# A change to a kernel

A Trainium2 kernel in raw Bass. Each change is traced through the code before it is run; then its result is given, and at the end why.

## The inputs

From the reference program:

~~~python
D_MODEL = 2048
BATCH = 1
SEQ = 256
DEPTH = 1
DEC_BATCH = 8
DEC_SEQ = 1
PAST_LEN = 2048
PAGE_SIZE = 128
HEAD_DIM = 128
HEADS_PER_GROUP = 4
ATT_GROUPS = ((128, 1), (512, 4), (2048, 16))
N_ATT_GROUPS = len(ATT_GROUPS)
N_ATT_HEADS = N_ATT_GROUPS * HEADS_PER_GROUP
ATT_WIDTH = N_ATT_HEADS * HEAD_DIM
ATT_OUT_WIDTH = HEADS_PER_GROUP * HEAD_DIM
ATT_SCALE = HEAD_DIM ** -0.5
ROPE_THETA = 10000.0
QBLOCK = 128
SSM_WIDTH = D_MODEL // 2
SSM_GROUP = 16
SSM_GROUPS = SSM_WIDTH // SSM_GROUP
SSM_STATE = 64
D_FF = ((8 * D_MODEL // 3 + 127) // 128) * 128
IN_WIDTH = 3 * ATT_WIDTH + SSM_WIDTH + 2 * D_MODEL
RMS_EPS = 1e-6
kernel_name = "dilated_attn_s5_gated_macaron_step"
~~~

The reference program's inputs, by name, type and shape:

~~~text
x_prompt: float32 [1, 256, 2048]
x_sample: float32 [8, 1, 2048]
cache_kv_w128: float32 [1, 8, 2, 128, 4, 128]
cache_kv_w512: float32 [1, 8, 2, 512, 4, 128]
cache_kv_w2048: float32 [1, 8, 2, 2048, 4, 128]
state_ssm_re: float32 [1, 8, 64, 64]
state_ssm_im: float32 [1, 8, 64, 64]
ffn1_norm: float32 [1, 2048]
ffn1_w_gate: float32 [1, 2048, 5504]
ffn1_w_up: float32 [1, 2048, 5504]
ffn1_w_down: float32 [1, 5504, 2048]
mix_norm: float32 [1, 2048]
w_in: float32 [1, 2048, 9728]
q_norm: float32 [1, 12, 128]
k_norm: float32 [1, 12, 128]
ssm_lambda_re: float32 [1, 64, 64]
ssm_lambda_im: float32 [1, 64, 64]
ssm_log_dt: float32 [1, 64]
ssm_b_re: float32 [1, 64, 64, 16]
ssm_b_im: float32 [1, 64, 64, 16]
ssm_c_re: float32 [1, 64, 16, 64]
ssm_c_im: float32 [1, 64, 16, 64]
ssm_d: float32 [1, 1024]
glu_w: float32 [1, 1024, 1024]
glu_b: float32 [1, 1024]
w_attn_branch: float32 [1, 512, 2048]
w_ssm_branch: float32 [1, 1024, 2048]
w_out: float32 [1, 2048, 2048]
ffn2_norm: float32 [1, 2048]
ffn2_w_gate: float32 [1, 2048, 5504]
ffn2_w_up: float32 [1, 2048, 5504]
ffn2_w_down: float32 [1, 5504, 2048]
~~~

## The kernel

This version passes the check below. Parts that the changes do not touch are left out, as marked.

~~~python
import numpy as np
import concourse.bass as bass
from concourse import mybir
D = 2048
P = 128
KD = D // P
NT = 256
NS = 8
T = NT + NS
FF = 5504
HD = 128
NSLOT = 4
GROUPS = ((128, 1), (512, 4), (2048, 16))
NG = len(GROUPS)
NH = NG * NSLOT
BACK = 128
SW = 1024
SC = SW // P
NTILE = 32
STEP = 4
NB = NT // STEP
# ... lines 22 to 34 left out
MIX_PHASES = [("u", 4, 4, 1), ("q", 6, 4, 1), ("k", 6, 4, 1), ("v", 6, 4, 1), ("gates_a", 8, 4, 1),
              ("gates_b", 4, 8, 2), ("attn_branch", 2, 4, 4), ("glu", 2, 4, 2), ("ssm_branch", 4, 4, 2),
# ... lines 37 to 42 left out
LAST = ORDER[-1][0]
VEC_LOADS = (("ffn1_norm", 0, 16), ("mix_norm", 16, 16), ("ffn2_norm", 32, 16), ("q_norm", 48, 12),
             ("k_norm", 60, 12), ("glu_b", 72, 8))
V_NORM, V_HEAD, V_GLU, NV = (0, 16, 32), 48, 72, 80
# ... lines 47 to 53 stand in the diff
    past = 2048
    pos = np.concatenate([np.arange(NT), np.full(NS, past)]).astype(np.float32)
    inv = np.power(np.float32(10000.0), -np.arange(HD // 2, dtype=np.float32) * np.float32(2.0 / HD))
# ... lines 57 to 60 left out
    for first, width, base in ((0, P, C_MASK0), (P, NT, C_MASK1)):
        q, k = np.arange(first, first + P)[:, None], np.arange(width)[None, :]
        for g, (_, dil) in enumerate(GROUPS):
            ok = (k <= q) & (q - k <= BACK * dil) & ((q - k) % dil == 0)
# ... lines 65 to 68 left out
        self.name, self.iters, self.slabs, self.groups = name, iters, slabs, groups
# ... lines 70 to 78 left out
    for name, iters, slabs, groups in ORDER:
# ... lines 80 to 86 left out
def below(n, limit):
    return isinstance(n, int) and n < limit
def loop(eng, ph, body, peel=0, tail=0):
    if ph.iters - peel - tail == 1:
        peel = ph.iters - tail
    for i in range(peel):
        body(i)
    if ph.iters - tail > peel:
        with eng.Fori(peel, ph.iters - tail) as i:
            body(i)
    for i in range(ph.iters - tail, ph.iters):
        body(i)
# ... lines 99 to 105 left out
def build_layer(nc, A, O):
    f32, f32r = mybir.dt.float32, mybir.dt.float32r
    ALU, ACT, AX = mybir.AluOpType, mybir.ActivationFunctionType, mybir.AxisListType
    PH, TOTAL = plan()
    END = 229344
    top = [16512]
    def region(nbytes):
        at = top[0]
# ... lines 114 to 127 left out
    CH = 4 * KD * T
# ... lines 129 to 133 left out
    ident, mean_w, head_w, ones = (tile(n, [P, P]) for n in ("ident", "mean_w", "head_w", "ones"))
# ... lines 135 to 137 left out
    RX = region(CH)
    x_t = tile("x_t", [P, KD, T], f32, RX)
    u4, att_v, qb1 = tiles(RX, CH, ("u4", [P, NTILE, NS + NB + NS]),
                           ("att_v", [P, NSLOT, T]),
                           ("qb1", [P, NSLOT * HD]))
# ... lines 143 to 153 left out
    RT = region(5 * 8 * T)
# ... lines 155 to 159 left out
    att_hi, att_lo = tiles(RT + 8 * T, 32 * T, ("att_hi", [P, NSLOT, T], f32r), ("att_lo", [P, NSLOT, T], f32r))
# ... lines 161 to 168 left out
    RM = region(QKV)
    qk, v_tok = tiles(RM, QKV, ("qk", [P, 2 * NH, T]),
                      ("v_tok", [P, 2, NH * HD]))
    tab0, tab1, z_out, d_tmp, z_in, xs, p_tmp, sv = tiles(
        RM, QKV, ("tab0", [P, TB]), ("tab1", [P, TB]), ("z_out", [P, 2, 4 * NB]), ("d_tmp", [P, 2, 4 * NB]), ("z_in", [P, 2, 4 * NB]),
        ("xs", [P, 2, 4, NS + 1 + NB]), ("p_tmp", [P, 2, 4 * NB]), ("sv", [P, 2, 4 * NB]))
    tab = [tab0, tab1]
# ... lines 176 to 181 left out
    RV = RR + RRN - 6 * 2048
    vu = [tile(f"vu{k}", [P, NSLOT * HD], f32, RV + 2048 * k) for k in range(6)]
# ... lines 184 to 190 left out
    vec_rows, prm_rows, log_dt, x0_rows = tiles(RM, 4096, ("vec_rows", [P, P]), ("prm_rows", [P, P]), ("log_dt", [P, 2]),
                                                ("x0_rows", [P, 2, 2, P]))
    BASE2 = 4 * (2 * NTILE * NB + NTILE * NB + 2 * NTILE * NB // 2)
    pre, bb_t, ca5, kbig, ca_tmp, im_tmp, c_cur, c_t, b_tmp, d_mask = tiles(
# ... lines 195 to 197 left out
    x0_t = tile("x0_t", [P, 2, NS, NTILE])
    s_new = tile("s_new", [P, 2, NTILE, NS])
# ... lines 200 to 204 left out
    pt_dec = tile("pt_dec", [P, NG, NS * NSLOT])
# ... lines 206 to 209 left out
    pb = nc.alloc_psum_tensor("pb", [P, 4, 512], f32)
    ssm_tab = nc.dram_tensor("ssm_tab", [SC, P, TB], f32).ap()
    q_dram = nc.dram_tensor("q_dram", [NG * NS, NSLOT * HD], f32).ap()
    kv_dram = nc.dram_tensor("kv_dram", [2, NG, NS, NSLOT * HD], f32).ap()
    x_dram = nc.dram_tensor("x_dram", [P, KD * T], f32).ap()
    y_dram = nc.dram_tensor("y_dram", [2, SC, P // 2, 4 * (NS + NB)], f32).ap()
    def sems(names):
        return [nc.alloc_semaphore(n) for n in names.split()]
    slab_loaded = [nc.alloc_semaphore(f"slab_loaded{k}") for k in range(RING)]
    hi_ready, lo_ready, slab_used, evacuated = sems("hi_ready lo_ready slab_used evacuated")
    const_ready, samples_loaded, vec_loaded, vec_t, vec_ready, rows_t, x_ready = sems(
        "const_ready samples_loaded vec_loaded vec_t vec_ready rows_t x_ready")
    half_loaded, w0_hi, w0_lo, xs_t, xs_ready, xs_hi = sems("half_loaded w0_hi w0_lo xs_t xs_ready xs_hi")
    rows_loaded = [nc.alloc_semaphore(f"rows_loaded{k}") for k in range(4)]
    sq_ready, ssq_ready, ssq_zero, xhi_ready, xlo_ready = sems("sq_ready ssq_ready ssq_zero xhi_ready xlo_ready")
    mean_ready, sd_ready, rstd_ready = sems("mean_ready sd_ready rstd_ready")
    gate_ready, silu_ready, hid_ready, acthi_ready, actlo_ready = sems("gate_ready silu_ready hid_ready acthi_ready actlo_ready")
    par_loaded, dt_loaded, dt_rows, prm_t, prm_ready, dt_ready = sems("par_loaded dt_loaded dt_rows prm_t prm_ready dt_ready")
    angles_ready, trig_ready, den_ready, inv_ready, step_done = sems("angles_ready trig_ready den_ready inv_ready step_done")
# ... lines 229 to 235 stand in the diff
    heads_t, rows_ready, rows_stored, v_new_ready, samples_t, samples_ready, qk_new_ready = sems(
        "heads_t rows_ready rows_stored v_new_ready samples_t samples_ready qk_new_ready")
    ku_loaded = [nc.alloc_semaphore(f"ku_loaded{k}") for k in range(4)]
    qb_loaded = [nc.alloc_semaphore(f"qb_loaded{k}") for k in range(3)]
    vu_loaded = [nc.alloc_semaphore(f"vu_loaded{k}") for k in range(2)]
    prod_ready, sc_ready, kq_ready, ds_done, dmax_ready, dexp_ready, dec_step, diag_ready, dt_done, dec_ready = sems(
        "prod_ready sc_ready kq_ready ds_done dmax_ready dexp_ready dec_step diag_ready dt_done dec_ready")
    vs_ready, v_step, v_sum_ready, pv_done, pv_read = sems("vs_ready v_step v_sum_ready pv_done pv_read")
# ... lines 244 to 249 stand in the diff
        "y_stored yt_loaded yl_loaded gelu_ready zhi_ready zlo_ready sgl_ready shi_ready slo_ready")
    xnew_step, st_t, st_rows_ready = sems("xnew_step st_t st_rows_ready")
    att_hi_ready, att_lo_ready, sig_ready, prod_s, m_ready, x_back = sems("att_hi_ready att_lo_ready sig_ready prod_s m_ready x_back")
    yt_ready, yrow_ready, stored = sems("yt_ready yrow_ready stored")
    half_used, last_added, last_moved = sems("half_used last_added last_moved")
    def q_end(name):
        return PH[name].slab0 + PH[name].iters * PH[name].slabs
# ... lines 257 to 263 left out
    K_STORED, QK_STORED, ROWS_STORED = 48, 80, 144
    SAMPLES = NG * NS * NSLOT
    caches = [A["cache_kv_w128"][0], A["cache_kv_w512"][0], A["cache_kv_w2048"][0]]
    new_caches = [O["kv128_s"][0], O["kv512_s"][0], O["kv2048_s"][0]]
    prompt_kv = [O["kv128_p"][0, 0], O["kv512_p"][0, 0], O["kv2048_p"][0, 0]]
    UNIT_LOAD, UNIT_USE = 17, 13
    UNITS = [(g, b) for g in range(NG) for b in range(NS)]
    E0, M0 = TB_E, TB_M
    PV = 4 * (NS + NB)
    YD, YS, YW = P, P + 2 * (NS + NB), NS + NB
    def halves(ap):
        return ap.rearrange("p n (i j) -> p n i j", i=2)
    def by_parity(ap):
        return ap.rearrange("p n (j i) -> p n i j", i=2)
    def in_order(ap):
        return ap.rearrange("p (i j) -> p j i", i=2)
    H0, H1 = slice(0, NT // 2), slice(NT // 2, T // 2)
    block = nc.Block()
    with block:
        @block.sync
        def _(sync):
            n_stored = [0]
            def put(ph, i, j, src, kt=KS, mt=256):
                slot, turn, n = ph.slab(i, j)
                if not below(n, RING):
                    sync.wait_ge(lo_ready, n - (RING - 1))
                dst = raw[:, slot, 0:kt, :]
                if mt == P:
                    dst = raw[:, slot, :, :].rearrange("p a (b m) -> p (a b) m", b=2)
                src = src.rearrange("(k p) m -> p k m", p=P)
# ... lines 294 to 300 left out
            def shift(g, row, rows, times=1):
                src = caches[g][:, :, bass.ds(row + 1, rows)].rearrange("b t n h d -> (b t) n (h d)")
                dst = new_caches[g][:, :, bass.ds(row, rows)].rearrange("b t n h d -> (b t) n (h d)")
# ... lines 304 to 350 left out
            for name, col0 in (("u", UOFF), ("q", 0), ("k", NH * HD), ("v", 2 * NH * HD), ("gates_a", GOFF)):
                ph = PH[name]
                for i in range(ph.iters):
                    for j in range(4):
# ... lines 355 to 369 left out
                        if 8 <= q_slab < 32:
# ... lines 371 to 377 left out
                            for g in range(2):
                                row, at = 32 * jj + 16 * g, 64 * (jj % 2) + 16 * s
                                sync.dma_start(u4[at:at + 16, 2 * (jj // 2) + g::4, col:col + width],
                                               u_t[row:row + 16, :, part * NB:part * NB + width]).then_inc(u4_loaded, 16)
                        if 0 <= v_slab - UNIT_LOAD < len(UNITS):
# ... lines 383 to 390 left out
                            dil = GROUPS[g][1]
                            src = caches[g][b, 0].rearrange("(m r) h d -> m r (h d)", r=dil)[:, 0, :]
                            sync.dma_start(ku[n % 4][:], src).then_inc(ku_loaded[n % 4], 16)
                            if n >= 3:
                                sync.wait_ge(prod_ready, n - 2)
# ... lines 396 to 398 left out
            def store_y(k):
                sync.wait_ge(y_read, k + 1)
                for p in range(2):
                    sync.dma_start(y_dram[p, bass.ds(k, 1)].rearrange("o r (a c) -> (o r) a c", a=4),
                                   u4[64 * p:64 * p + 64, bass.ds(4 * k, 4), 0:NS + NB]).then_inc(y_stored, 16)
            def load_y(half, m):
                jj, g = m // 2, m % 2
                if m == 0:
                    sync.wait_ge(y_stored, 128 * half + 128)
# ... lines 408 to 448 stand in the diff
                    if g == 3:
                        store_y(6 + i)
            loop(sync, PH["attn_branch"], attn_branch, 2)
# ... lines 452 to 457 left out
            loop(sync, PH["glu"], glu, 2)
# ... lines 459 to 474 left out
        def _(act):
            def split_hi(ph, i, j):
                slot, turn, n = ph.slab(i, j)
# ... lines 478 to 513 left out
            def ssm_params(i, j):
                if i == 2 and j == 2:
                    act.wait_ge(prm_t, 1)
                    act.activation(vec[:, KD:NV], pb[:, 1, P + KD:P + NV], ACT.Copy).then_inc(prm_ready, 1)
                    act.activation(prm[:], pb[:, 1, 0:P], ACT.Copy).then_inc(prm_ready, 1)
                    act.activation(x0_t[:].rearrange("p a b t -> p (a b t)"), pb[:, 2, :], ACT.Copy).then_inc(prm_ready, 1)
# ... lines 520 to 525 left out
            def store_table(i, j):
                def row(i, c0, c1):
                    return ssm_tab[bass.ds(i, 1), :, c0:c1].rearrange("o p c -> (o p) c")
                if j == 1 and not below(i, 1):
                    act.wait_ge(kbig_ready, i)
# ... lines 531 to 541 stand in the diff
                for nm in names:
                    ph = PH[nm]
                    if nm.startswith("down"):
# ... lines 545 to 552 left out
                        loop(act, ph, down, ph.iters if nm == LAST else 0)
                        continue
                    w = 1 if nm.startswith("single") else 2
                    half = ph.slabs // 2
                    def up(i):
                        h, tile0 = HID0[nm] + i, 10 if w == 1 else 2 * i
                        for j in range(ph.slabs):
# ... lines 560 to 578 left out
                            if nm == "up01" and j == 4:
# ... lines 580 to 584 left out
                                for g in range(2):
                                    at = slice(64 * g, 64 * g + 64)
# ... lines 587 to 612 left out
            def head_rows(x, j):
                for e in turned_pairs(x):
                    if j == turned_at(e):
                        c0 = 256 * (e % 2)
# ... lines 617 to 638 left out
            def attention(i, j):
# ... lines 640 to 648 left out
                if i % 2 == 1 and j == 1:
                    act.wait_ge(p_t, h + 1)
                    act.activation(probs_t[:, 0:8], pb[:, 0:2, :].rearrange("p a (b c) -> p (a b) c", b=4), ACT.Copy)
                    act.activation(probs_t[:, 8], pb[:, 2, 0:P], ACT.Copy).then_inc(pt_ready, 1)
                if i % 2 == 1 and j == 3:
                    act.wait_ge(att_done, h + 1)
                    act.activation(att_v[:, h, 0:NT], pb[:, 3, 0:NT], ACT.Copy).then_inc(att_read, 1)
                if i == 7 and j == 0:
                    act.wait_ge(att_read, 3)
                    act.wait_ge(sc_ready, len(UNITS))
                    act.wait_ge(prod_ready, len(UNITS))
                    act.activation(halves(att_hi[:, 0:3])[:, :, :, H0], by_parity(att_v[:, 0:3, 0:NT]), ACT.Copy).then_inc(att_hi_ready, 1)
                if i == 5 and j == 0:
# ... lines 662 to 707 stand in the diff
                act.activation(gates[:, bass.ds(c, 2), :], gates[:, bass.ds(c, 2), :], ACT.Sigmoid).then_inc(sig_ready, 1)
            def vec_load(k, sem):
                name, row, rows = VEC_LOADS[k]
                src = A[name][0]
                if len(src.shape) == 1:
                    src = src.rearrange("(r c) -> r c", c=P)
                act.dma_start(vec_rows[row:row + rows, :], src).then_inc(sem, 16)
            def more_loads(c):
                if c == 2:
                    act.dma_start(log_dt[64:96, :], A["ssm_log_dt"][0].rearrange("(t g) -> t g", g=2)).then_inc(dt_loaded, 16)
                    for row, name in ((0, "ssm_lambda_re"), (32, "ssm_lambda_im")):
                        act.dma_start(prm_rows[row:row + 32, :], A[name][0].rearrange("(t g) s -> t (g s)", g=2)).then_inc(par_loaded, 16)
                if c in (3, 4):
                    for t in (2 * c - 6, 2 * c - 5):
                        for g in range(2):
                            src = A["ssm_d"][0].rearrange("(k t g c) -> t g k c", k=SC, t=4, g=2)[t, g]
                            act.dma_start(prm_rows[96 + SC * g:96 + SC * g + SC, 32 * t:32 * t + 32].rearrange("k (a c) -> k a c", a=2),
                                          src[:, None, :].to_broadcast([SC, 2, 16])).then_inc(par_loaded, 16)
                if c in (5, 6):
                    ri, name = c - 5, ("state_ssm_re", "state_ssm_im")[c - 5]
                    act.dma_start(x0_rows[:, ri], A[name][0].rearrange("(k b) (t g) s -> (b t) k (g s)", k=2, g=2)).then_inc(par_loaded, 16)
                if 3 <= c < 8:
# ... lines 730 to 736 stand in the diff
            first_hi(0)
            act.wait_ge(half_loaded, 16)
# ... lines 739 to 764 left out
            for i in range(2):
                for g in range(4):
# ... lines 767 to 773 left out
                    if i == 1 and g in (1, 3):
# ... lines 775 to 780 left out
                        half = slice(4 * n, 4 * n + 4)
# ... lines 782 to 832 left out
        def _(dve):
# ... lines 834 to 1037 left out
            def decode(i, j):
# ... lines 1039 to 1050 left out
                if (i, j) == (6, 3):
# ... lines 1052 to 1056 left out
                    dstep(dve.tensor_tensor(att_new[:, 0], att_new[:, 0], att_new[:, 1], ALU.add))
                    dve.tensor_tensor(att_new[:, 0], att_new[:, 0], att_new[:, 2], ALU.add).then_inc(dec_ready, 1)
            def add_values(k):
                dve.wait_ge(pv_done, k + 1)
                dve.tensor_tensor(att_v[:, :, bass.ds(NT + k, 1)], pb[:, 0, PV:PV + NSLOT, None],
                                  att_new[:, 0, bass.ds(NSLOT * k, NSLOT), None], ALU.add).then_inc(pv_read, 1)
            def read_y(k):
                y = u4[:, bass.ds(4 * k, 4), 0:YW].rearrange("p (h g) c -> p h g c", g=2)
                dve.wait_ge(xr_ready, k + 1)
                dve.wait_ge(xi_ready, k + 1)
                dve.tensor_copy(x_fin[:, :, bass.ds(4 * k, 4)], xs[:, :, :, NS + NB])
# ... lines 1068 to 1130 stand in the diff
            dve.memset(mean_w[:], 1.0 / D).then_inc(const_ready, 1)
            dve.wait_ge(vec_t, 1)
            dve.tensor_copy(vec[:, 0:KD], pb[:, 3, 0:KD]).then_inc(vec_ready, 1)
# ... lines 1134 to 1249 left out
        def _(pe):
# ... lines 1251 to 1492 left out
            def decode(i, j):
                if (i, j) == (4, 2):
                    pe.wait_ge(sc_ready, len(UNITS))
                    pe.wait_ge(kq_ready, 1)
                    pe.wait_ge(att_read, 2)
                    for g in range(NG):
                        pe.transpose(pb[0:32, 3, g * P:(g + 1) * P], sc_dec[:, g].rearrange("p b h -> p (b h)"), ident[:])
                    for g in range(NG):
                        ins = pe.matmul(pb[0:32, 3, NG * P + g:NG * P + g + 1], kq[:, g].rearrange("p b h -> p (b h)"), ones[:, 0:1],
                                        start=True, stop=True)
                    ins.then_inc(ds_done, 1)
                if (i, j) == (6, 2):
                    pe.wait_ge(diag_ready, 1)
                    pe.wait_ge(att_read, 3)
                    for g in range(NG):
                        pe.transpose(pb[:, 3, g * 32:(g + 1) * 32], dec_p[:, g * P:(g + 1) * P], ident[0:32, 0:32])
                    pe.matmul(pb[:, 3, P:P + 96], ones[0:32, :], dec_diag[:].rearrange("p a b -> p (a b)"),
# ... lines 1510 to 1517 stand in the diff
                        ins = pe.matmul(pb[64 * a:64 * a + 64, 2 + half, YD + g * YW:YD + (g + 1) * YW], tab[h][at, c0:c0 + 64],
                                        u4[at, bass.ds(4 * k + 2 * a + g, 1), 0:YW], start=True, stop=True)
# ... lines 1520 to 1528 stand in the diff
                            t = 2 * a + half
                            at, c0 = slice(64 * g, 64 * g + 64), TB_C + (2 * t + ri) * 64
# ... lines 1531 to 1569 stand in the diff
            pe.wait_ge(const_ready, 2)
            keep_warm(8)
# ... lines 1572 to 1642 left out
        def _(pool):
# ... lines 1644 to 1657 left out
            def parameters():
# ... lines 1659 to 1712 left out
                step(pool.tensor_copy(em_tab[:, 2], scr[:, 19, :, None].to_broadcast([P, NTILE, NB])))
# ... lines 1714 to 1719 left out
                while n < NB:
                    if 2 * n == NB:
                        pool.wait_ge(slab_used, PH["down00"].slab0 + 2)
                    ur, ui = (scr[:, k, :, None].to_broadcast([P, NTILE, n]) for k in u)
                    cmul(em_tab[:, 0, :, n:2 * n], em_tab[:, 1, :, n:2 * n], em_tab[:, 0, :, 0:n], em_tab[:, 1, :, 0:n], ur, ui,
                         ctmp[:, 0, :, 0:n], ctmp[:, 1, :, 0:n])
# ... lines 1726 to 1732 stand in the diff
                step(pool.memset(kbig[:], 0.0))
                for t in range(4):
                    step(pool.tensor_copy(d_mask[32 * t:32 * t + 32, :], ident[32 * t:32 * t + 32, 32 * t:32 * t + 32]))
                return step
            def half_b(i, step):
# ... lines 1738 to 1741 left out
                for ri, (x, y, op) in enumerate((((0, 0), (1, 1), ALU.subtract), ((0, 1), (1, 0), ALU.add))):
# ... lines 1743 to 1790 left out
            def store_prompt(kv, g):
                pool.wait_ge(rows_ready, 6 * kv + 2 * g + 2)
                src = v_tok[:, :, g * 512:(g + 1) * 512] if kv else k_rows
                dst = prompt_kv[g][kv].rearrange("n h d -> n (h d)")
# ... lines 1795 to 1810 left out
            pool.dma_start(q_dram.rearrange("r (h d) -> (r h) d", h=NSLOT), s_rows[0:SAMPLES, 0:HD]).then_inc(rows_stored, 16)
            pool.dma_start(kv_dram[0].rearrange("g b (h d) -> (g b h) d", h=NSLOT), s_rows[0:SAMPLES, HD:2 * HD]).then_inc(rows_stored, 16)
            for n in range(len(UNITS)):
# ... lines 1814 to 1817 left out
            pool.dma_start(kv_dram[1].rearrange("g b (h d) -> (g b h) d", h=NSLOT), s_rows[0:SAMPLES, 2 * HD:3 * HD]).then_inc(rows_stored, 16)
            q_s = qk[:, 0:NH, NT:T].rearrange("p (g h) b -> p g b h", g=NG)
            k_s = qk[:, NH:2 * NH, NT:T].rearrange("p (g h) b -> p g b h", g=NG)
            pool.tensor_tensor(kq[:], q_s, k_s, ALU.mult).then_inc(kq_ready, 1)
# ... lines 1822 to 1837 stand in the diff
                    pool.tensor_tensor(p_tmp[:, 1], sv[:, 1], E[:, 1], ALU.mult).then_inc(zr_step, 1)
                    pool.wait_ge(zr_step, 4 * k + 2)
                    pool.tensor_tensor(z_in[:, 0], p_tmp[:, 0], p_tmp[:, 1], ALU.add).then_inc(zr_ready, 1)
                    pool.wait_ge(scan_ready, 2 * k + 2)
                    pool.tensor_tensor(p_tmp[:, 0], z_out[:, 0], E[:, 0], ALU.mult).then_inc(zr_step, 1)
# ... lines 1843 to 1852 stand in the diff
                for g in range(2):
                    row, at = 32 * jj + 16 * g, 64 * (jj // 2)
                    pool.dma_start(ys_v[row:row + 16], u4[at:at + 16, 2 * (jj % 2) + g::4, 0:NS]).then_inc(yl_loaded, 16)
            pool.wait_ge(pv_done, NS)
# ... lines 1857 to 1859 left out
            for ri, (x, y, op) in enumerate(((0, 1, ALU.subtract), (1, 0, ALU.add))):
                step(pool.tensor_tensor(tmp[0], ar, x0_t[:, x], ALU.mult))
                step(pool.tensor_tensor(tmp[1], ai, x0_t[:, y], ALU.mult))
# ... lines 1863 to 1895 left out
~~~

## The check

Each version is built for the chip and then run in the instruction-level simulator with its race detector on. The run must end, and the outputs must be finite and agree with the reference within bounds. A version can fail by a data race, a semaphore race, a deadlock, NaN or inf, wrong values, a read of memory that it has not written, or a refusal by the build. The simulator fills memory that was never written with NaN and refuses most reads of bytes that still belong to an earlier tile.

## Change 1, to the kernel above

~~~diff
--- before.py
+++ after.py
@@ -47,7 +47,7 @@
 C_COS, C_SIN, C_MASK0 = 0, T, 2 * T
 C_MASK1 = C_MASK0 + NG * P
 NC = C_MASK1 + NG * NT
-TB_B, TB_C, TB_K, TB_E, TB_M, TB = 0, 512, 1024, 1280, 1792, 2048
+TB_B, TB_K, TB_E, TB_M, TB_C, TB = 0, 512, 768, 1280, 1536, 2048
 MAGIC = 1.5 * 2.0 ** 23
 TWO_PI = (6.28125, 0.0019350051879882812, 3.0199157663e-07)
 def shape_constants():
@@ -229,7 +229,7 @@
     tab_stored, e_stored, b_loaded, pre_ready, bb_done, bbt_ready, ca_ready, ca_im_ready, k_done, kbig_ready = sems(
         "tab_stored e_stored b_loaded pre_ready bb_done bbt_ready ca_ready ca_im_ready k_done kbig_ready")
     ca_step, k_step = sems("ca_step k_step")
-    d_zero, lags_open = sems("d_zero lags_open")
+    lags_open, = sems("lags_open")
     u_ready, u4_zero, u4_loaded, spilled, const_loaded = sems("u_ready u4_zero u4_loaded spilled const_loaded")
     head_sq, stat_done, head_sd_ready, head_inv, head_r_ready, t1_ready, rot_ready, cos_ready, qk_ready = sems(
         "head_sq stat_done head_sd_ready head_inv head_r_ready t1_ready rot_ready cos_ready qk_ready")
@@ -244,6 +244,7 @@
     s_done, sm_ready, sm_step, nmax_ready, exp_ready, inv_sum, pn_ready, p_t, pt_ready, att_done, att_read = sems(
         "s_done sm_ready sm_step nmax_ready exp_ready inv_sum pn_ready p_t pt_ready att_done att_read")
     tab_loaded = [nc.alloc_semaphore(f"tab_loaded{k}") for k in range(2)]
+    out_tab_loaded = nc.alloc_semaphore("out_tab_loaded")
     xs_zero, su_done, sv_ready, zr_ready, zi_step, zr_step, scan_ready, xi_ready, xr_ready, y_done, y_read = sems(
         "xs_zero su_done sv_ready zr_ready zi_step zr_step scan_ready xi_ready xr_ready y_done y_read")
     y_stored, yt_loaded, yl_loaded, gelu_ready, zhi_ready, zlo_ready, sgl_ready, shi_ready, slo_ready = sems(
@@ -408,41 +409,58 @@
                 row, t = 32 * jj + 16 * g, 2 * (jj % 2) + g
                 src = y_dram[jj // 2, 4 * half:4 * half + 4].rearrange("k (s c) (a n) -> c (k s) a n", s=STEP, a=4)[:, :, t, NS:NS + NB]
                 sync.dma_start(yt_v[row:row + 16, 4 * half:4 * half + 4, :].rearrange("c k (s n) -> c (k s) n", s=STEP), src).then_inc(yt_loaded, 16)
+            def table_in(i, h):
+                k = 2 * i + h
+                if below(i, 1):
+                    if h == 0:
+                        sync.wait_ge(att_done, NSLOT)
+                else:
+                    sync.wait_ge(su_done, 2 * k - 2)
+                    sync.wait_ge(xr_ready, k - 1)
+                    sync.wait_ge(xi_ready, k - 1)
+                src = ssm_tab[bass.ds(k, 1), :, 0:TB_C].rearrange("o p c -> (o p) c")
+                sync.dma_start(tab[h][:, 0:TB_C], src).then_inc(tab_loaded[h], 16)
+            def table_out(i, h):
+                k = 2 * i + h
+                if not below(i, 1):
+                    sync.wait_ge(y_done, k - 1)
+                    sync.wait_ge(out_tab_loaded, 16 * k)
+                elif h == 1:
+                    sync.wait_ge(out_tab_loaded, 16)
+                src = ssm_tab[bass.ds(k, 1), :, TB_C:TB].rearrange("o p c -> (o p) c")
+                sync.dma_start(tab[h][:, TB_C:TB], src).then_inc(out_tab_loaded, 16)
+            def values_in(i, h):
+                if below(i, 1):
+                    if h == 0:
+                        sync.wait_ge(prod_ready, len(UNITS))
+                        sync.wait_ge(qk_ready, 2 * NH)
+                        sync.wait_ge(rows_stored, ROWS_STORED)
+                        for kv in range(2):
+                            for g in range(NG):
+                                dst = new_caches[g][:, kv, GROUPS[g][0] - 1].rearrange("b h d -> b (h d)")
+                                sync.dma_start(dst, kv_dram[kv, g]).then_inc(stored, 16)
+                                n_stored[0] += 16
+                else:
+                    sync.wait_ge(pv_done, 2 * i + h - 1)
+                for g, (_, dil) in enumerate(GROUPS):
+                    src = caches[g].rearrange("b t (m r) h d -> b t m r (h d)", r=dil)[bass.ds(2 * i + h, 1), 1, :, 0, :]
+                    sync.dma_start(vu[3 * h + g][:], src.rearrange("o m c -> (o m) c")).then_inc(vu_loaded[h], 16)
             def gates_b(i, ph=PH["gates_b"]):
+                opening = below(i, 1)
                 for j in range(8):
                     put(ph, i, j, cols(w_in, 512 * (j % 4), 512, GOFF + D + i * 512 + 256 * (j // 4)))
-                    if j in (1, 5):
-                        h = j // 4
-                        if below(i, 1):
-                            if h == 0:
-                                sync.wait_ge(prod_ready, len(UNITS))
-                                sync.wait_ge(qk_ready, 2 * NH)
-                                sync.wait_ge(rows_stored, ROWS_STORED)
-                                for kv in range(2):
-                                    for g in range(NG):
-                                        dst = new_caches[g][:, kv, GROUPS[g][0] - 1].rearrange("b h d -> b (h d)")
-                                        sync.dma_start(dst, kv_dram[kv, g]).then_inc(stored, 16)
-                                        n_stored[0] += 16
-                        else:
-                            sync.wait_ge(pv_done, 2 * i + h - 1)
-                        for g, (_, dil) in enumerate(GROUPS):
-                            src = caches[g].rearrange("b t (m r) h d -> b t m r (h d)", r=dil)[bass.ds(2 * i + h, 1), 1, :, 0, :]
-                            sync.dma_start(vu[3 * h + g][:], src.rearrange("o m c -> (o m) c")).then_inc(vu_loaded[h], 16)
+                    if j in ((1, 5) if opening else (0, 4)):
+                        values_in(i, j // 4)
+                    if j in ((3, 7) if opening else (1, 5)):
+                        table_in(i, j // 4)
                     if j in (3, 7):
-                        h = j // 4
-                        if below(i, 1):
-                            if h == 0:
-                                sync.wait_ge(att_done, NSLOT)
-                        else:
-                            sync.wait_ge(y_done, 2 * i + h - 1)
-                        src = ssm_tab[bass.ds(2 * i + h, 1)].rearrange("o p c -> (o p) c")
-                        sync.dma_start(tab[h][:], src).then_inc(tab_loaded[h], 16)
-                        if not below(i, 1):
-                            store_y(2 * i + h - 2)
+                        table_out(i, j // 4)
+                        if not opening:
+                            store_y(2 * i + j // 4 - 2)
                     if isinstance(i, int) and i == ph.iters - 1 and j < 4:
                         load_y(0, 2 * j)
                         load_y(0, 2 * j + 1)
-            loop(sync, PH["gates_b"], gates_b, 1, 1)
+            loop(sync, PH["gates_b"], gates_b, 4)
             def attn_branch(i, ph=PH["attn_branch"]):
                 for g in range(4):
                     put(ph, i, g, cols(A["w_attn_branch"][0], 0, 512, (4 * i + g) * 256))
@@ -531,11 +549,11 @@
                     act.dma_start(row(i - 1, TB_K, TB_E), kbig[:].rearrange("p a g c -> p (a g c)")).then_inc(tab_stored, 16)
                 if j == 5:
                     act.wait_ge(bbt_ready, i + 1)
-                    act.dma_start(row(i, TB_B, TB_C), bb_t[:]).then_inc(tab_stored, 16)
+                    act.dma_start(row(i, TB_B, TB_K), bb_t[:]).then_inc(tab_stored, 16)
                 if j == 7:
                     act.wait_ge(ca_ready, i + 1)
                     act.wait_ge(ca_im_ready, i + 1)
-                    act.dma_start(row(i, TB_C, TB_K).rearrange("p (a c) -> p a c", a=8),
+                    act.dma_start(row(i, TB_C, TB).rearrange("p (a c) -> p a c", a=8),
                                   ca5[:].rearrange("p t a c -> p (t a) c")[:, :, 32:]).then_inc(tab_stored, 16)
             def ffn(f):
                 names = [f"up{f}0", f"down{f}0", f"up{f}1", f"down{f}1", f"up{f}2", f"single{f}", f"down{f}2"]
@@ -662,46 +680,49 @@
                     act.wait_ge(dmax_ready, 1)
                     act.activation(dec_p[:], pb[0:32, 3, 0:NG * P + NG], ACT.Exp, bias=stat[0:32, 9:10], scale=SCALE,
                                    accum_out=stat[0:32, 10:11]).then_inc(dexp_ready, 1)
+            def scale_values(k, h, turn):
+                act.wait_ge(vu_loaded[h], 48 * turn + 48)
+                if below(k, 1):
+                    act.wait_ge(dec_ready, 1)
+                for g in range(NG):
+                    for hh in range(NSLOT):
+                        v = vu[3 * h + g][:, hh * HD:(hh + 1) * HD]
+                        ins = act.activation(v, v, ACT.Copy, scale=pt_dec[:, g, bass.ds(NSLOT * k + hh, 1)])
+                ins.then_inc(vs_ready, 1)
+            def state_in(k):
+                act.wait_ge(su_done, 2 * k + 1)
+                if below(k, 1):
+                    act.wait_ge(xs_zero, 1)
+                else:
+                    act.wait_ge(scan_ready, 2 * k)
+                    act.wait_ge(y_done, k)
+                s_ps = pb[:, 0:2, 0:288].rearrange("p h (a r c) -> p r a h c", a=2, r=2)
+                for ri in range(2):
+                    act.activation(sv[:, ri].rearrange("p (a h c) -> p a h c", a=2, h=2), s_ps[:, ri, :, :, 0:NB], ACT.Copy)
+                    act.activation(s_new[:, ri, bass.ds(4 * k, 4), :].rearrange("p (a h) c -> p a h c", h=2),
+                                   s_ps[:, ri, :, :, NB:NB + NS], ACT.Copy)
+                for ri in range(2):
+                    ins = act.activation(xs[:, ri, :, 0:NS], x0_t[:, ri, :, bass.ds(4 * k, 4)].rearrange("p b t -> p t b"), ACT.Copy)
+                ins.then_inc(sv_ready, 1)
+                act.wait_ge(su_done, 2 * k + 2)
+                act.activation(u4[:, bass.ds(4 * k, 4), 0:YW].rearrange("p (h g) c -> p h g c", g=2),
+                               pb[:, 2:4, YD:YD + 2 * YW].rearrange("p h (g c) -> p h g c", g=2), ACT.Copy).then_inc(sv_ready, 1)
             def gates_b(i, ph=PH["gates_b"]):
+                opening, last = below(i, 1), isinstance(i, int) and i == ph.iters - 1
                 for j in range(8):
                     split_hi(ph, i, j + LEAD)
-                    if j in (0, 3):
-                        h = j // 3
-                        k = 2 * i + h
-                        act.wait_ge(vu_loaded[h], 48 * i + 48)
-                        if below(i, 1) and h == 0:
-                            act.wait_ge(dec_ready, 1)
-                        for g in range(NG):
-                            for hh in range(NSLOT):
-                                v = vu[3 * h + g][:, hh * HD:(hh + 1) * HD]
-                                ins = act.activation(v, v, ACT.Copy, scale=pt_dec[:, g, bass.ds(NSLOT * k + hh, 1)])
-                        ins.then_inc(vs_ready, 1)
-                    if j in (1, 4):
-                        h = j // 4
-                        k = 2 * i + h
-                        act.wait_ge(su_done, 2 * k + 1)
-                        if below(i, 1) and h == 0:
-                            act.wait_ge(xs_zero, 1)
-                        else:
-                            act.wait_ge(scan_ready, 2 * k)
-                            act.wait_ge(y_done, k)
-                        s_ps = pb[:, 0:2, 0:288].rearrange("p h (a r c) -> p r a h c", a=2, r=2)
-                        for ri in range(2):
-                            act.activation(sv[:, ri].rearrange("p (a h c) -> p a h c", a=2, h=2), s_ps[:, ri, :, :, 0:NB], ACT.Copy)
-                            act.activation(s_new[:, ri, bass.ds(4 * k, 4), :].rearrange("p (a h) c -> p a h c", h=2),
-                                           s_ps[:, ri, :, :, NB:NB + NS], ACT.Copy)
-                        for ri in range(2):
-                            ins = act.activation(xs[:, ri, :, 0:NS], x0_t[:, ri, :, bass.ds(4 * k, 4)].rearrange("p b t -> p t b"), ACT.Copy)
-                        ins.then_inc(sv_ready, 1)
-                    if j in (2, 5):
-                        k = 2 * i + j // 4
-                        act.wait_ge(su_done, 2 * k + 2)
-                        act.activation(u4[:, bass.ds(4 * k, 4), 0:YW].rearrange("p (h g) c -> p h g c", g=2),
-                                       pb[:, 2:4, YD:YD + 2 * YW].rearrange("p h (g c) -> p h g c", g=2), ACT.Copy).then_inc(sv_ready, 1)
-                    if below(i, 1) and j == 0:
+                    if j in ((1, 5) if opening else (0, 4)):
+                        state_in(2 * i + j // 4)
+                    if opening and j == 0:
+                        scale_values(0, 0, 0)
+                    if j == 3:
+                        scale_values(2 * i + 1, 1, i)
+                    if j == 7 and not last:
+                        scale_values(2 * i + 2, 0, i + 1)
+                    if opening and j == 0:
                         act.wait_ge(att_read, NSLOT)
                         act.activation(halves(att_hi[:, 3:4])[:, :, :, H0], by_parity(att_v[:, 3:4, 0:NT]), ACT.Copy).then_inc(att_hi_ready, 1)
-                    if isinstance(i, int) and i == ph.iters - 1 and j == 6:
+                    if last and j == 6:
                         act.wait_ge(pv_read, NS)
                         act.activation(halves(att_hi[:])[:, :, :, H1], by_parity(att_v[:, :, NT:T]), ACT.Copy).then_inc(att_hi_ready, 1)
             def sigmoid(c):
@@ -730,7 +751,6 @@
                     vec_load(c - 2, par_loaded)
             vec_load(0, vec_loaded)
             act.wait_ge(const_ready, 2)
-            act.wait_ge(d_zero, 1)
             act.activation(small[:, 2:3], eps_t, ACT.Copy)
             act.wait_ge(vec_ready, 1)
             sample_hi()
@@ -1068,63 +1088,63 @@
                 dve.wait_ge(sv_ready, 2 * k + 2)
                 dve.wait_ge(y_done, k + 1)
                 dve.tensor_tensor(y, y, pb[:, 2:4, YS:YS + 2 * YW].rearrange("p g (h c) -> p h g c", h=2), ALU.add).then_inc(y_read, 1)
+            def state_turn_in(k, h):
+                E, M = tab[h][:, E0:M0].rearrange("p (a c) -> p a c", a=2), tab[h][:, M0:TB_C]
+                dve.wait_ge(sv_ready, 2 * k + 1)
+                if not below(k, 1):
+                    dve.wait_ge(xi_ready, k)
+                dve.tensor_tensor(d_tmp[:, 0], sv[:, 1], E[:, 0], ALU.mult).then_inc(zi_step, 1)
+                dve.tensor_tensor(d_tmp[:, 1], sv[:, 0], E[:, 1], ALU.mult).then_inc(zi_step, 1)
+                dve.wait_ge(zi_step, 5 * k + 2)
+                dve.tensor_tensor(z_in[:, 1], d_tmp[:, 0], d_tmp[:, 1], ALU.subtract).then_inc(zi_step, 1)
+                dve.wait_ge(zi_step, 5 * k + 3)
+                if not below(k, 1):
+                    dve.wait_ge(xr_ready, k)
+                dve.tensor_tensor_scan(z_out[:, 1], M, z_in[:, 1], 0.0, ALU.mult, ALU.add).then_inc(scan_ready, 1)
+                dve.wait_ge(zr_ready, k + 1)
+                dve.tensor_tensor_scan(z_out[:, 0], M, z_in[:, 0], 0.0, ALU.mult, ALU.add).then_inc(scan_ready, 1)
+            def state_turn_back(k, h, last):
+                E = tab[h][:, E0:M0].rearrange("p (a c) -> p a c", a=2)
+                dve.wait_ge(scan_ready, 2 * k + 2)
+                dve.tensor_tensor(d_tmp[:, 0], z_out[:, 0], E[:, 1], ALU.mult).then_inc(zi_step, 1)
+                dve.tensor_tensor(d_tmp[:, 1], z_out[:, 1], E[:, 0], ALU.mult).then_inc(zi_step, 1)
+                if last:
+                    dve.wait_ge(att_hi_ready, 3)
+                    dve.tensor_tensor(halves(att_lo[:])[:, :, :, H1], by_parity(att_v[:, :, NT:T]),
+                                      halves(att_hi[:].bitcast(f32))[:, :, :, H1], ALU.subtract).then_inc(att_lo_ready, 1)
+                dve.wait_ge(zi_step, 5 * k + 5)
+                if below(k, 1):
+                    dve.wait_ge(xs_zero, 1)
+                else:
+                    dve.wait_ge(y_read, k)
+                dve.tensor_tensor(xs[:, 1, :, NS + 1:NS + 1 + NB], d_tmp[:, 0].rearrange("p (t c) -> p t c", t=4),
+                                  d_tmp[:, 1].rearrange("p (t c) -> p t c", t=4), ALU.add).then_inc(xi_ready, 1)
             def gates_b(i, ph=PH["gates_b"]):
+                opening, at_end = below(i, 1), isinstance(i, int) and i == ph.iters - 1
                 for j in range(8):
                     split_lo(ph, i, j + LEAD)
-                    if j == 4:
-                        read_y(2 * i)
-                    if j in (1, 4):
-                        h = j // 4
-                        k = 2 * i + h
-                        E, M = tab[h][:, E0:M0].rearrange("p (a c) -> p a c", a=2), tab[h][:, M0:TB]
-                        dve.wait_ge(sv_ready, 2 * k + 1)
-                        if not (below(i, 1) and h == 0):
-                            dve.wait_ge(xi_ready, k)
-                        dve.tensor_tensor(d_tmp[:, 0], sv[:, 1], E[:, 0], ALU.mult).then_inc(zi_step, 1)
-                        dve.tensor_tensor(d_tmp[:, 1], sv[:, 0], E[:, 1], ALU.mult).then_inc(zi_step, 1)
-                        dve.wait_ge(zi_step, 5 * k + 2)
-                        dve.tensor_tensor(z_in[:, 1], d_tmp[:, 0], d_tmp[:, 1], ALU.subtract).then_inc(zi_step, 1)
-                        dve.wait_ge(zi_step, 5 * k + 3)
-                        if not (below(i, 1) and h == 0):
-                            dve.wait_ge(xr_ready, k)
-                        dve.tensor_tensor_scan(z_out[:, 1], M, z_in[:, 1], 0.0, ALU.mult, ALU.add).then_inc(scan_ready, 1)
-                        dve.wait_ge(zr_ready, k + 1)
-                        dve.tensor_tensor_scan(z_out[:, 0], M, z_in[:, 0], 0.0, ALU.mult, ALU.add).then_inc(scan_ready, 1)
-                    last = isinstance(i, int) and i == ph.iters - 1 and j == 5
+                    if j in ((1, 5) if opening else (0, 4)):
+                        k = 2 * i + j // 4
+                        if not below(k, 1):
+                            read_y(k - 1)
+                        state_turn_in(k, j // 4)
+                    last = at_end and j == 5
                     if last:
                         add_values(NS - 1)
-                    if j in (2, 5):
-                        h = j // 4
-                        k = 2 * i + h
-                        E = tab[h][:, E0:M0].rearrange("p (a c) -> p a c", a=2)
-                        dve.wait_ge(scan_ready, 2 * k + 2)
-                        dve.tensor_tensor(d_tmp[:, 0], z_out[:, 0], E[:, 1], ALU.mult).then_inc(zi_step, 1)
-                        dve.tensor_tensor(d_tmp[:, 1], z_out[:, 1], E[:, 0], ALU.mult).then_inc(zi_step, 1)
-                        if last:
-                            dve.wait_ge(att_hi_ready, 3)
-                            dve.tensor_tensor(halves(att_lo[:])[:, :, :, H1], by_parity(att_v[:, :, NT:T]),
-                                              halves(att_hi[:].bitcast(f32))[:, :, :, H1], ALU.subtract).then_inc(att_lo_ready, 1)
-                        dve.wait_ge(zi_step, 5 * k + 5)
-                        if below(i, 1) and h == 0:
-                            dve.wait_ge(xs_zero, 1)
-                        else:
-                            dve.wait_ge(y_read, k)
-                        dve.tensor_tensor(xs[:, 1, :, NS + 1:NS + 1 + NB], d_tmp[:, 0].rearrange("p (t c) -> p t c", t=4),
-                                          d_tmp[:, 1].rearrange("p (t c) -> p t c", t=4), ALU.add).then_inc(xi_ready, 1)
+                    if j in ((2, 6) if opening else (1, 5)):
+                        state_turn_back(2 * i + j // 4, j // 4, last)
                     if j in (2, 5) and not last:
                         add_values(2 * i + j // 4)
-                    if below(i, 1) and j == 0:
+                    if opening and j == 0:
                         dve.wait_ge(att_hi_ready, 2)
                         dve.tensor_tensor(halves(att_lo[:, 3:4])[:, :, :, H0], by_parity(att_v[:, 3:4, 0:NT]),
                                           halves(att_hi[:, 3:4].bitcast(f32))[:, :, :, H0], ALU.subtract).then_inc(att_lo_ready, 1)
                     if j % 4 == 3:
                         g = j // 4
-                        if below(i, 1) and g == 0:
+                        if opening and g == 0:
                             dve.wait_ge(att_done, NSLOT)
                         times_rstd(gates[:, bass.ds(KD + 4 * i + 2 * g, 2), :], ph, i, g, j).then_inc(evacuated, 1)
-                    if j == 7 and not (isinstance(i, int) and i == ph.iters - 1):
-                        read_y(2 * i + 1)
-            dve.memset(prm_rows[96:P, :], 0.0).then_inc(d_zero, 1)
+            dve.memset(prm_rows[96:P, :], 0.0)
             dve.memset(eps_t, EPS)
             dve.memset(head_w[:], 1.0 / HD)
             dve.memset(ones[:], 1.0)
@@ -1510,8 +1530,6 @@
                               start=True, stop=True).then_inc(dt_done, 1)
             def y_direct(k):
                 h = k % 2
-                if k:
-                    pe.wait_ge(y_read, k)
                 for g in range(2):
                     for half, a in ((0, 0), (1, 1), (0, 1), (1, 0)):
                         at, c0 = slice(64 * half, 64 * half + 64), TB_K + (2 * a + g) * 64
@@ -1520,9 +1538,12 @@
                 ins.then_inc(su_done, 1)
             def y_products(k):
                 h = k % 2
+                pe.wait_ge(out_tab_loaded, 16 * k + 16)
                 pe.wait_ge(xr_ready, k + 1)
                 pe.wait_ge(xi_ready, k + 1)
                 pe.wait_ge(sv_ready, 2 * k + 2)
+                if k:
+                    pe.wait_ge(y_read, k)
                 for half in range(2):
                     for ri in range(2):
                         for g, a in ((0, 0), (1, 1), (0, 1), (1, 0)):
@@ -1531,39 +1552,41 @@
                             ins = pe.matmul(pb[64 * a:64 * a + 64, 2 + g, YS + half * YW:YS + (half + 1) * YW], tab[h][at, c0:c0 + 64],
                                             xs[at, ri, t, 0:YW], start=ri == 0, stop=ri == 1)
                 ins.then_inc(y_done, 1)
+            def state_products(k):
+                h = k % 2
+                pe.wait_ge(tab_loaded[h], 16 * (k // 2) + 16)
+                if k:
+                    pe.wait_ge(sv_ready, 2 * k)
+                else:
+                    pe.wait_ge(u4_loaded, 16 * 48)
+                    pe.wait_ge(att_read, NSLOT)
+                for m in range(4):
+                    for half, g in ((0, 0), (1, 1), (0, 1), (1, 0)):
+                        at, c0 = slice(64 * half, 64 * half + 64), TB_B + m * P + 64 * g
+                        ins = pe.matmul(pb[64 * g:64 * g + 64, half, m * (NS + NB):(m + 1) * (NS + NB)], tab[h][at, c0:c0 + 64],
+                                        u4[at, bass.ds(4 * k + 2 * (m // 2) + g, 1), NS:2 * NS + NB], start=True, stop=True)
+                ins.then_inc(su_done, 1)
+            def value_sums(k):
+                pe.wait_ge(v_sum_ready, k + 1)
+                if k:
+                    pe.wait_ge(pv_read, k)
+                for hh in range(NSLOT):
+                    ins = pe.matmul(pb[:, 0, PV + hh:PV + hh + 1], vu[3 * (k % 2)][:, hh * HD:(hh + 1) * HD], ones[:, 0:1],
+                                    start=True, stop=True)
+                ins.then_inc(pv_done, 1)
             def gates_b(i, ph=PH["gates_b"]):
                 for j in range(8):
                     if j % 4 == 0:
                         open_group(ph, i, j // 4)
                     slab_products(ph, i, j, j // 4, xg_hi, xg_lo, KS * (j % 4), KS, j % 4 == 0, j % 4 == 3)
-                    if j == 4 or (j == 7 and i < 3):
-                        y_products(2 * i + j // 5)
-                    if j in (1, 4):
-                        h = j // 4
-                        k = 2 * i + h
-                        pe.wait_ge(tab_loaded[h], 16 * i + 16)
-                        if below(i, 1) and h == 0:
-                            pe.wait_ge(u4_loaded, 16 * 48)
-                        else:
-                            pe.wait_ge(pv_read, k)
-                        for m in range(4):
-                            for half, g in ((0, 0), (1, 1), (0, 1), (1, 0)):
-                                at, c0 = slice(64 * half, 64 * half + 64), TB_B + m * P + 64 * g
-                                ins = pe.matmul(pb[64 * g:64 * g + 64, half, m * (NS + NB):(m + 1) * (NS + NB)], tab[h][at, c0:c0 + 64],
-                                                u4[at, bass.ds(4 * k + 2 * (m // 2) + g, 1), NS:2 * NS + NB], start=True, stop=True)
-                        ins.then_inc(su_done, 1)
                     if j in (2, 5):
-                        h = j // 4
-                        k = 2 * i + h
-                        if below(i, 1) and h == 0:
-                            pe.wait_ge(att_read, NSLOT)
+                        value_sums(2 * i + j // 4)
+                    if j in ((1, 5) if i == 0 else (0, 4)):
+                        k = 2 * i + j // 4
+                        if k:
+                            y_products(k - 1)
+                        state_products(k)
                         y_direct(k)
-                        pe.wait_ge(v_sum_ready, k + 1)
-                        pe.wait_ge(sv_ready, 2 * k + 1)
-                        for hh in range(NSLOT):
-                            ins = pe.matmul(pb[:, 0, PV + hh:PV + hh + 1], vu[3 * h][:, hh * HD:(hh + 1) * HD], ones[:, 0:1],
-                                            start=True, stop=True)
-                        ins.then_inc(pv_done, 1)
             def keep_warm(n):
                 for _ in range(n):
                     pe.transpose(pa[:, 3, 0:P], ident[:], ident[:])
@@ -1726,7 +1749,7 @@
                     cmul(S(w[0]), S(w[1]), S(u[0]), S(u[1]), S(u[0]), S(u[1]), S(14), S(15))
                     n, u, w = 2 * n, w, u
                 for k in range(SC):
-                    pool.dma_start(ssm_tab[k, :, TB_E:TB].rearrange("p (a t c) -> p a t c", a=3, t=4),
+                    pool.dma_start(ssm_tab[k, :, TB_E:TB_C].rearrange("p (a t c) -> p a t c", a=3, t=4),
                                    em_tab[:, :, 4 * k:4 * k + 4, :]).then_inc(e_stored, 16)
                 pool.wait_ge(e_stored, 16 * SC)
                 step(pool.memset(ca5[:, :, :, 0:16], 0.0))
@@ -1822,16 +1845,17 @@
             pool.wait_ge(att_done, NSLOT)
             pool.wait_ge(rows_stored, ROWS_STORED)
             pool.memset(xs[:, :, :, NS:NS + 1], 0.0).then_inc(xs_zero, 1)
+            def add_groups(k, h):
+                pool.wait_ge(vs_ready, k + 1)
+                pool.tensor_tensor(vu[3 * h][:], vu[3 * h][:], vu[3 * h + 1][:], ALU.add).then_inc(v_step, 1)
+                pool.wait_ge(v_step, k + 1)
+                pool.tensor_tensor(vu[3 * h][:], vu[3 * h][:], vu[3 * h + 2][:], ALU.add).then_inc(v_sum_ready, 1)
             def gates_b(i):
                 for h in range(2):
                     k = 2 * i + h
-                    pool.wait_ge(vs_ready, k + 1)
-                    pool.tensor_tensor(vu[3 * h][:], vu[3 * h][:], vu[3 * h + 1][:], ALU.add).then_inc(v_step, 1)
-                    pool.wait_ge(v_step, k + 1)
-                    pool.tensor_tensor(vu[3 * h][:], vu[3 * h][:], vu[3 * h + 2][:], ALU.add).then_inc(v_sum_ready, 1)
                     E = tab[h][:, E0:M0].rearrange("p (a c) -> p a c", a=2)
                     pool.wait_ge(sv_ready, 2 * k + 1)
-                    if not (below(i, 1) and h == 0):
+                    if not below(k, 1):
                         pool.wait_ge(xr_ready, k)
                     pool.tensor_tensor(p_tmp[:, 0], sv[:, 0], E[:, 0], ALU.mult).then_inc(zr_step, 1)
                     pool.wait_ge(zr_step, 4 * k + 1)
@@ -1843,10 +1867,13 @@
                     pool.wait_ge(zr_step, 4 * k + 3)
                     pool.tensor_tensor(p_tmp[:, 1], z_out[:, 1], E[:, 1], ALU.mult).then_inc(zr_step, 1)
                     pool.wait_ge(zr_step, 4 * k + 4)
-                    if not (below(i, 1) and h == 0):
+                    if not below(k, 1):
                         pool.wait_ge(y_read, k)
                     pool.tensor_tensor(xs[:, 0, :, NS + 1:NS + 1 + NB], p_tmp[:, 0].rearrange("p (t c) -> p t c", t=4),
                                        p_tmp[:, 1].rearrange("p (t c) -> p t c", t=4), ALU.subtract).then_inc(xr_ready, 1)
+                    if not (isinstance(k, int) and k == NS - 1):
+                        add_groups(k + 1, 1 - h)
+            add_groups(0, 0)
             loop(pool, PH["gates_b"], gates_b, 1, 1)
             pool.wait_ge(y_read, SC)
             for jj in range(4):
~~~

### Trace

1. The hunks, in order.
- Constants: the table row becomes B 0:512, K 512:768, E 768:1280, M 1280:1536, C 1536:2048.
- Semaphores: `d_zero` is removed and `out_tab_loaded` added.
- Sync: `table_in` (0:1536), `table_out` (1536:2048) and `values_in` are split out at new places; `loop(..., 4)`.
- Act `store_table`: new bounds for `bb_t` and `ca5`.
- Act `gates_b`: `scale_values` moves earlier, `state_in` goes to j 0/4 (1/5 when opening).
- Act: the `d_zero` wait goes.
- DVE: `read_y(k-1)`, `state_turn_in`, `state_turn_back` are regrouped; the `prm_rows` memset loses its increment.
- PE: `y_direct` loses `wait_ge(y_read, k)`, and `y_products` gains it plus `out_tab_loaded`. `state_products` waits `sv_ready` 2k in place of `pv_read` k. `value_sums` loses `sv_ready` 2k+1. PSUM `pb` banks 0 to 3.
- Pool: E/M store bounds; `add_groups(k+1)` follows step k.

2. Layout. `kbig` fills TB_K:TB_E = 256. E and M fill TB_E:TB_C = 768 = 3·4·64. `ca5` fills TB_C:TB = 512, `bb_t` fills 0:512. Readers use `M0:TB_C` and `TB_C + (2t+ri)*64`, whose maximum is 1536+448+64 = 2048. In bounds.

3. Is `prm_rows[96:P]` zeroed before the DMAs of `ssm_d`? The memset stands before `mean_w`'s `const_ready` increment on DVE, whose queue the Trainium skill calls strict FIFO. Act waits `const_ready` 2. The other incrementer is not printed, but the `eps_t` memset, read by Act just after, already rests on that same wait. Closed on the printed lines.

4. Are the table reloads ordered? `table_in(2)` waits `su_done` 2, `xr_ready` 1, `xi_ready` 1: B and K products, Pool's E reads and DVE's E/M reads of k=0 are over. For k=7: `su_done` 12, `xr/xi` 6, which is k=5. `table_out(2)` waits `y_done` 1, so the C reads of k=0 are over; k=7 waits `y_done` 6. The single `out_tab_loaded` carries both halves, but transfer k waits 16k first, so only one is in flight and PE's 16k+16 is its full count. `tab_loaded[h]` cannot be incremented for k+2 until `su_done` 2k+2, after PE's wait for k. No semaphore race.

5. Can the queues block each other? The opening order on PE is: state(0), direct(0) at j=1; values(0) at j=2; values(1), y(0), state(1), direct(1) at j=5. Values(1) needs `v_sum_ready` 2: Pool finishes k=0 and takes `vs_ready` 2, sent by Act at j=3 from the load issued after put 5. Put 5 needs only earlier `lo_ready`. Y(0) needs `out_tab_loaded` 16, issued at sync j=3. At (1,0), y(1) needs `out_tab_loaded` 32, issued at (0,7); state(2) needs the load after put (1,1), which needs `xr/xi` 1. Act at (0,7) wants `vu_loaded[0]` 96, from `values_in(2)` behind `pv_done` 1. At i=3: `add_groups(7)` follows k=6 and `vs_ready` 8 comes at j=3, so values(7) at j=5 proceeds and DVE's `add_values(7)` follows. No cycle appears. `RING` and `LEAD` are not printed.

6. Bytes on SBUF. `sv` is rewritten after `scan_ready` 2k, which follows both engines' E products. `xs[..., 0:NS]` is rewritten after `y_done` k. `xs` 9:73 is rewritten after `y_read` k, which follows the `x_fin` copy. `z_out` is rewritten after `xr_ready` k, `d_tmp` after `xi_ready` k. `vu` is reloaded after `pv_done` k-1. `read_y` covers 0 to 6 here as before. All ordered.

7. PSUM by columns. S is 0:288 in banks 0, 1; PV = 288 in bank 0; YD is 128:272 and YS 272:416 in banks 2, 3. S(k) and YD(k) are overwritten after `sv_ready` 2k, PV after `pv_read` k, YS after `y_read` k. Bytes are ordered. Is that enough? The Trainium skill's page on PSUM says two engines on one bank × quadrant collide even on disjoint columns, and that the guard must go by bank. So banks are checked next.

8. Banks 2 and 3. At the opening j=5 PE runs `y_products(0)`, `y_done` 1. DVE then runs `read_y(0)`, reading `pb[:, 2:4, YS:YS + 2 * YW]`. PE goes on: `state_products(1)` waits `tab_loaded[1]` 16 and `sv_ready` 2 (already held by `y_products(0)`), writes banks 0 and 1, then `y_direct(1)` writes `pb[64a:64a+64, 2 + half, YD + ...]` on all quadrants. Does any wait bring in `y_read` 1? `tab_loaded[1]` comes from a load with no y wait (`table_in(0, 1)`). None does; the removed `if k: pe.wait_ge(y_read, k)` was the one. A middle trip, k=4: `tab_loaded[0]` 48 comes from `table_in(4)`, which waits `su_done` 6, `xr/xi` 3, and sync's earlier `store_y` has waited at most `y_read` 2; `read_y(3)` would need 4. k=7: the last earlier `store_y` before `table_in(7)` is `store_y(4)`, `y_read` 5, and 7 is needed. Unordered on every trip.

9. Bank 0, values against state. Act's `state_in(0)` reads `pb[:, 0:2, 0:288]` after `su_done` 1. PE's `value_sums(0)` at j=2 waits only `v_sum_ready` 1, which descends from `scale_values(0, 0, 0)` at Act j=0, ahead of `state_in(0)`. It writes column 288 of bank 0. The removed `sv_ready` 2k+1 ordered them; with disjoint columns, nothing printed but the bank asked for it. A second unordered pair.

10. Bank 0, state against `add_values`. At j=5 PE issues `value_sums(1)` (`pv_done` 2), and DVE's `add_values(1)` reads PV. `state_products(1)` follows on PE with no `pv_read` 2; the next such wait is in `value_sums(2)`. Here DVE's own order helps: `state_turn_in(1)` stands before `add_values(1)` and needs state(1), so state(1) precedes the read, but through `sv_ready` 3. At (1,2) and (1,4), k=2 then 3: `add_values(2)` reads after `pv_done` 3, while `y_products(2)`, whose waits are `out_tab_loaded` 48, `xr/xi` 3, `sv_ready` 6 and `y_read` 2, and `state_products(3)` need no `pv_read` 3; DVE puts `add_values(2)` after `xi_ready` 3. Unordered: a third pair.

11. Forecast. Bytes, semaphore counts and progress hold on the printed lines. What is left is same-bank access by two engines with no ordering. The pair met first is step 9 in bank 0, then step 8 in banks 2 and 3, which recurs for k = 1 to 7 with PE only sixteen small matmuls behind `y_done`. The check counts a bank conflict as a data race. The doubt is whether the detector works by bank or by byte: by byte alone this version would pass, the riskiest access then being `y_direct(k)` over YD(k-1), closed by `pe.wait_ge(sv_ready, 2 * k)`. The bank race is the likelier result.

Verdict before the run: it fails with a data race (chance of passing: 39 in 100).

### Result

The version failed with a data race.

~~~text
PsumBankConflict: PSUM bank conflict (core 0): PE WRITE(pb) and the earlier Activation READ(pb) both use PSUM bank 4, partitions 0-31, and nothing orders them: the earlier instruction is Activation instruction #694 and engine PE is only synchronized with Activation instructions through #688.
Prior Instruction I-3743 : ACT Activation out=[dt.float32@s_new_150_set+256:[[512, 128], [1, 32]]] in=[dt.float32@pb_set+136:[[2048, 128], [144, 2], [512, 2], [1, 8]], 0, 1, 0] func=ActivationFunctionType.Copy 
Current Instruction I-13824 :  PE Matmult wait:S[v_sum_ready]>=1 out=[dt.float32@pb_set+288:[[2048, 128], [1, 1]]] in=[dt.float32@ones_57_set:[[128, 128], [1, 1]], dt.float32@vu0_115_set:[[512, 128], [1, 128]]] start_tensor_calc=True stop_tensor_calc=True tile_size=(128, 128) tile_position=(0, 0) 
~~~

## Trying a fix

Step 9 of the trace found this pair: PE I-13824, `value_sums(0)`, writes column 288 while Activation #694 (I-3743), in `state_in(0)`, reads the same bank; PE is synchronized only through #688. Steps 8 and 10 name the sibling pairs, mended too.

~~~diff
--- before.py
+++ after.py
@@ -1530,4 +1530,6 @@
                               start=True, stop=True).then_inc(dt_done, 1)
             def y_direct(k):
+                if k:
+                    pe.wait_ge(y_read, k)
                 h = k % 2
                 for g in range(2):
@@ -1557,4 +1559,5 @@
                 pe.wait_ge(tab_loaded[h], 16 * (k // 2) + 16)
                 if k:
+                    pe.wait_ge(pv_read, k)
                     pe.wait_ge(sv_ready, 2 * k)
                 else:
@@ -1569,4 +1572,6 @@
             def value_sums(k):
                 pe.wait_ge(v_sum_ready, k + 1)
+                if k != 1:
+                    pe.wait_ge(sv_ready, 2 * k + 1)
                 if k:
                     pe.wait_ge(pv_read, k)
~~~

`sv_ready` 2k+1 puts `value_sums(k)` behind `state_in(k)`. For k=1 it would deadlock, since `value_sums(1)` precedes `state_products(1)`; there `sv_ready` 1 already covers `state_in(0)`. `pv_read` k and `y_read` k order the other pairs, and DVE can reach both without state k. The remaining risk is a stall through left-out slab waits or a conflict first exposed later, such as one at the unprinted tail; both look small. Chance of passing: 85 in 100.

The patched version passed the check.

The pass confirms that the three added waits suffice in the simulator and that nothing deadlocks; it was not run on a chip. The patch cures the fault. It gives up the overlap of `value_sums` with `state_in`, and of `y_direct(k)` with `read_y(k - 1)`, which change 1 had opened. It also rules out an overlap of `state_products(k)` with `add_values(k - 1)`; whether left-out lines already ordered that pair on every trip is not printed. The `y_read` wait left in `y_products` is now redundant. No run tested the `y_read` or `pv_read` hunk alone, so neither is proven necessary.

## Why change 1 failed

The deciding rule is in the message and in the Trainium skill's PSUM page: two engines may not touch one bank × quadrant unordered, even at disjoint columns. Before the change, `pe.wait_ge(sv_ready, 2 * k + 1)` gave that order. The page says a real overlap raises `PSUM_COLLISION` and mostly corrupts the read, so a chip would be harmed when timing overlaps (not run).

The trace in hindsight. The forecast was right: step 9 decided it, and step 11 ranked that pair first. No printed line contradicts steps 8 and 9. Step 10's "Unordered" rests in part on left-out lines: whether `open_group` or the value of `LEAD` brings in a later DVE signal by j=4 is not printed. Steps 3 and 5 also lean on unprinted lines, the second `const_ready` incrementer and `RING` and `LEAD`. The result settles the doubt in step 11: for two engines' accesses to PSUM the detector judges by bank and partitions, not by bytes. The failing run did not reach the pairs of steps 8 and 10; in the patched version `y_read` k before `y_direct(k)` and `pv_read` k before `state_products(k)` order them.

To carry over. When a change moves or drops a wait between two engines that access PSUM, list every read and write by bank and quadrant, not by columns, and find the wait or chain of waits that orders each pair of accesses by different engines to one bank and quadrant, including small results parked in a corner of a shared bank.
